# Two-layer hybrid transformer: SSD with attention, MLA, modulated norms, gated FFN

A Trainium2 kernel in Tile, and a series of changes to it. Each change is traced through the code, then its result is given.

The kernel runs a layer of SSD plus softmax attention with an FFN, then a layer of MLA with an FFN, on four latent and two context row tiles of 128 tokens. `WStream` loads weight pieces by DMA and splits each into a float32r `hi` and `lo` for TensorE, while `AdaStream` loads the modulation weights; both take slots of tag `f` (14 slots). Python generators interleave a main stream with side work through `drive`, which by default finishes the side work when the main stream ends. TensorE writes PSUM tiles whose names `ptags` maps to shared tags, ScalarE and VectorE evacuate them, and both with GpSimd normalise and split the results in SBUF. The framework orders reads and writes of tiles, and the order of first writes within a tag decides who gets the next free slot.

## The inputs

The reference program's inputs, by name, type and shape:

~~~text
x: float32 [1, 512, 1024]
c: float32 [1, 1024]
ctx: float32 [1, 256, 1024]
c_ctx: float32 [1024]
ada_w: float32 [2, 1024, 6144]
ada_b: float32 [2, 6144]
norm1_g: float32 [2, 1024]
norm2_g: float32 [2, 1024]
ffn_w_up: float32 [2, 1024, 5632]
ffn_w_down: float32 [2, 2816, 1024]
ab_w_in: float32 [1, 1024, 4640]
ab_w_out: float32 [1, 2048, 1024]
ssd_conv_w: float32 [1, 3, 2048]
ssd_conv_b: float32 [1, 2048]
ssd_a_log: float32 [1, 2, 16]
ssd_dt_bias: float32 [1, 2, 16]
ssd_d: float32 [1, 16]
ssd_norm_g: float32 [1, 1024]
att_q_g: float32 [1, 64]
att_k_g: float32 [1, 64]
mla_w_in: float32 [1, 1024, 672]
mla_q_norm_g: float32 [1, 384]
mla_w_uq: float32 [1, 384, 1536]
mla_kv_norm_g: float32 [1, 256]
mla_w_ukv: float32 [1, 256, 2048]
mla_w_o: float32 [1, 1024, 1024]
final_norm_g: float32 [1024]
~~~

## The kernel

This version passes the check below. Parts that the changes do not touch are left out, as marked.

~~~python
from contextlib import ExitStack
from itertools import islice
import numpy as np
import concourse.bass as bass
import concourse.tile as tile
from concourse import mybir
from concourse._compat import with_exitstack
F32 = mybir.dt.float32
F32R = mybir.dt.float32r
AF = mybir.ActivationFunctionType
ALU = mybir.AluOpType
AX = mybir.AxisListType
PSUM = bass.MemoryType.PSUM
DRAM = bass.MemoryType.DRAM
P = 128
D = 1024
KD = 8
NL = 4
NT = 6
TL = NL * P
TA = NT * P
HID = 2816
EPS = 1e-6
TP = 772
XBC0 = 1024
DT0 = 3072
Q0 = 3104
K0 = 4128
ADA_RATIO = 0.25
ADA_DVE = 0.14
Y_RATIO = 0.1
MLA_DELAY = 0
WO_AHEAD = 2
SPLIT_AHEAD = 4
LATE = 2
S_STEPS = 3.5
WA0 = 8
G1 = "b2"
G2 = "mm"
WRAW0 = 1
WHL0 = 1
NORM_DELAY = 0
SSD_STEPS = "s0 l00 s1 l01 s2 l10 s3 l11 s4 y0 l20 s5 l21 y1 l30 l31 y2 y3".split()
SSD_ORDER = ((4, 5, 0, 1, 2, 3), (5, 4, 3, 2, 1, 0))
FFN_PARTS = ((0, 1), (2, 3, 4), (5, 6, 7), (8, 9, 10))
MLA_SCALE = 96.0 ** -0.5
def r32(ap):
    return ap.bitcast(F32)
def tcol(t):
    o = t * P + (t >= NL)
    return slice(o, o + P)
def drive(main, side=None, ratio=1.0, rest=True):
    acc = 0.0
    for _ in main:
        if side is None:
            continue
        acc += ratio
        while acc >= 1.0:
            acc -= 1.0
            if next(side, "end") == "end":
                side = None
                break
    if side is not None and rest:
        for _ in side:
            pass
def chain(*gens):
    for g in gens:
        yield from g
class Halves:
    def __init__(self, src):
        self.src, self.shape = src.rearrange("p k (h s e) -> p k h s e", s=2, e=64), src.shape
    def load(self, nc, t):
        d = t.rearrange("p k (s h e) -> p k s h e", s=2, e=64)
        for k in range(self.shape[1]):
            for s in range(2):
                nc.sync.dma_start(d[:, k, s], self.src[:, k, :, s])
class WStream:
    def __init__(self, k, name):
        self.k, self.name = k, name
        self.plan = []
        self.raw, self.hl = {}, {}
        self.nd = self.ns = 0
        self.nraw, self.nhl = 2, 4
        self.live = 0
        self.pat = "P"
        self.stop = 1 << 30
    def add(self, srcs):
        i = len(self.plan)
        self.plan.extend(srcs)
        return list(range(i, len(self.plan)))
    def dma(self):
        src = self.plan[self.nd]
        t = self.k.f([P] + list(src.shape[1:]), F32, "wr")
        if isinstance(src, Halves):
            src.load(self.k.nc, t)
        else:
            self.k.nc.sync.dma_start(t, src)
        self.raw[self.nd] = t
        self.nd += 1
    def split(self):
# ... lines 101 to 106 left out
        lo = k.f(list(raw.shape), F32R, "wl")
        nc.scalar.activation(hi, raw, AF.Copy)
        eng = nc.gpsimd if self.pat[i % len(self.pat)] == "P" else nc.vector
        eng.tensor_tensor(lo, raw, r32(hi), op=ALU.subtract)
        self.hl[i] = (hi, lo)
        self.live += 1
        self.ns += 1
    def lim(self, nraw, nhl):
        self.nraw, self.nhl = nraw, nhl
        self.pump()
    def pump(self):
        while True:
            go = False
            while self.nd < min(len(self.plan), self.stop + self.nraw) and len(self.raw) < self.nraw:
                self.dma()
                go = True
            if self.ns < self.nd and self.live < self.nhl and self.ns < self.stop:
                self.split()
                go = True
            if not go:
                return
    def get(self, i):
        while self.ns <= i:
            self.split()
        return self.hl[i]
    def free(self, i):
        if i in self.hl:
            del self.hl[i]
            self.live -= 1
        self.pump()
class Kern:
    def __init__(self, ctx, tc, a, out, dbg=None):
        self.ctx, self.tc, self.nc, self.a, self.out = ctx, tc, tc.nc, a, out
        self.dbg = dbg or {}
        self.n = 0
        self.cp = ctx.enter_context(tc.tile_pool(name="cp", bufs=1))
        self.smp = ctx.enter_context(tc.tile_pool(name="smp", bufs=3))
        self.fp = ctx.enter_context(tc.tile_pool(name="fp", bufs=14))
        self.sp = ctx.enter_context(tc.tile_pool(name="sp", bufs=33))
        self.dp = ctx.enter_context(tc.tile_pool(name="dp", bufs=1, space=DRAM))
        self.pp = None
        self.ep = None
    def nm(self, s):
        self.n += 1
        return f"{s}{self.n}"
    def f(self, shape, dt=F32, name="f"):
        return self.fp.tile(shape, dt, tag="f", name=self.nm(name))
    def s(self, shape, dt=F32, name="s"):
        return self.sp.tile(shape, dt, tag="s", name=self.nm(name))
    def e(self, shape, dt=F32, name="e"):
        return self.ep.tile(shape, dt, tag="e", name=self.nm(name))
    def small(self, n, name="m"):
        return self.smp.tile([P, n], F32, tag=name, bufs=3, name=self.nm(name))
    def med(self, n, name):
        tag = self.mtags.get(name, name)
        return self.mp.tile([P, n], F32, tag=tag, bufs=self.mbufs[tag], name=self.nm(name))
    def meds(self, tags, **bufs):
        self.mtags, self.mbufs = tags, bufs
        return self.tc.tile_pool(name=self.nm("mp"), bufs=1)
    def c(self, shape, dt=F32, name="c"):
        return self.cp.tile(shape, dt, name=self.nm(name))
    def ps(self, name, shape):
        tag = self.ptags.get(name, name)
        if tag == "b2":
            t = self.pA.tile([P, 2, 512], F32, tag=tag, bufs=2, name=self.nm(name))
            return t if shape == [P, 2, 512] else t[:, 0, 0:shape[1]]
        return self.pp.tile(shape, F32, tag=tag, bufs=self.pbufs[tag], name=self.nm(name))
    def psum(self, tags, **bufs):
        self.ptags, self.pbufs = tags, bufs
        return self.tc.tile_pool(name=self.nm("pp"), bufs=1, space=PSUM)
    def dump(self, name, *pairs):
        if name in self.dbg:
            for dst, src in pairs:
                self.nc.sync.dma_start(dst(self.dbg[name]), src)
    def tr(self, out, in_, n=P):
        self.nc.tensor.transpose(out, in_, self.ident[:n, :n])
    def tr_r(self, out, in_, n=P):
        self.nc.tensor.transpose(out.bitcast(F32R), in_, self.identr[:n, :n])
    def rstd(self, ss, n, cols, name="rs"):
        nc = self.nc
        m = self.small(cols, name + "m")
        nc.vector.tensor_scalar(m, ss, 1.0 / n, EPS, op0=ALU.mult, op1=ALU.add)
        r = self.small(cols, name)
        nc.gpsimd.tensor_tensor(r, m, self.mhalf[:, 0:cols], op=ALU.pow)
        return r
    def piece(self, w, kt0, nk, c0, ncols):
        return w[kt0 * P:(kt0 + nk) * P, c0:c0 + ncols].rearrange("(k p) f -> p k f", p=P)
    def block_pieces(self, w, kt0, nk, c0, ncols, per):
        return [self.piece(w, kt0 + i, min(per, nk - i), c0, ncols) for i in range(0, nk, per)]
# ... lines 196 to 268 left out
    def setup3(self):
# ... lines 270 to 285 left out
        self.rB = None
    def ada(self, l, ch):
        nc = self.nc
        ps = self.ps("ada", [P, 256])
# ... lines 290 to 321 left out
    def ada_dve(self, l, ch, nv):
        nc = self.nc
        ids = self.ada_ids[l, ch]
        nh = len(ids) * nv // KD
        per = len(ids) // nh
        w = D // nh
        nj = 4 // nh
        for h in range(nh):
            acc = self.e([P, nv, w], F32, "acc")
            for n, i in enumerate(ids[h * per:(h + 1) * per]):
                raw = self.WA.raw_get(i)
                for kk in range(raw.shape[1]):
                    kt = n * raw.shape[1] + kk
                    for v in range(nv):
                        c = self.sst[:, kt, v:v + 1]
                        if kt:
                            nc.vector.scalar_tensor_tensor(acc[:, v], in0=raw[:, kk], scalar=c, in1=acc[:, v], op0=ALU.mult, op1=ALU.add)
                        else:
                            nc.vector.tensor_scalar(acc[:, v], raw[:, kk], c, None, op0=ALU.mult)
                    yield
                self.WA.raw_free(i)
            ps = self.ps("ada", [P, 256])
            for j in range(nj):
                for v in range(nv):
                    nc.tensor.matmul(ps[32 * j:32 * j + 32, :], self.one[:, 2 - v:34 - v], acc[:, v, j * 256:(j + 1) * 256],
                                     start=(v == 0), stop=(v == nv - 1))
            self.ada_fin(l, ch, ps, nv, h * nj, nj)
            yield
    def ada_fin(self, l, ch, ps, nv=2, j0=0, nj=4):
# ... lines 351 to 353 left out
        if ch in (2, 5):
# ... lines 355 to 359 left out
            for v in range(nv):
                row = self.dp.tile([4, 256], F32, name=self.nm("gd"))
# ... lines 362 to 376 left out
    def gate(self, l, ch, v):
        out = self.e([P, D], F32, "gate")
        self.nc.sync.dma_start(out, self.gd[l, ch, v].rearrange("j c -> (j c)").unsqueeze(0).broadcast_to([P, D]))
        return out
    def norm_half(self, xt, xn, s2, nb):
        c = slice(nb * 512, nb * 512 + 512)
        self.nc.scalar.activation(xn[:, c], xt[:, c], AF.Square, scale=D ** -0.5, accum_out=s2[:, nb:nb + 1])
    def rstd2(self, s2):
        nc = self.nc
        m = self.small(1, "rsm")
        nc.vector.tensor_scalar(m, s2[:, 0:1], s2[:, 1:2], EPS, op0=ALU.add, op1=ALU.add)
        r = self.small(1, "rs")
        nc.gpsimd.tensor_tensor(r, m, self.mhalf[:, 0:1], op=ALU.pow)
        return r
    def norm_b(self, xn, t, hi, lo, A, B):
        nc = self.nc
        for h in range(2):
# ... lines 394 to 408 left out
    def split(self, src, hi, lo, eng=None):
        nc = self.nc
        nc.scalar.activation(hi, src, AF.Copy)
        (eng or nc.gpsimd).tensor_tensor(lo, src, r32(hi), op=ALU.subtract)
    def pairtiles(self, n, name):
        return [self.s([P, TA], F32R, name + "h") for _ in range(n)], [self.s([P, TA], F32R, name + "l") for _ in range(n)]
    def gemm_t(self, hi, lo, k0, ids, tiles, ncols, evac, W=None, last_free=True):
        nc = self.nc
        W = W or self.W
# ... lines 418 to 439 left out
    def plan(self):
# ... lines 441 to 443 left out
        W = self.W
# ... lines 445 to 478 left out
    def plan_ffn(self, l):
        a, W, bp = self.a, self.W, self.block_pieces
        up, dn = a["ffn_w_up"][l], a["ffn_w_down"][l]
        pre = []
        for p, pairs in enumerate(FFN_PARTS):
            for j in pairs:
                gs = bp(up, 0, KD, 256 * j, 256, 4)
                self.i_up[l, j] = (pre + W.add(gs[len(pre):]), W.add(bp(up, 0, KD, HID + 256 * j, 256, 4)))
                pre = []
            if p + 1 < len(FFN_PARTS):
                pre = W.add(bp(up, 0, KD, 256 * FFN_PARTS[p + 1][0], 256, 4)[:1])
            self.i_dn[l, p] = [W.add(bp(dn, 2 * pairs[0], 2 * len(pairs), 512 * i, 512, 2)) for i in range(2)]
# ... lines 491 to 575 left out
    def dt_prep(self):
        nc = self.nc
        V = nc.vector
# ... lines 579 to 631 left out
    def conv_tile(self, ids, m0, ct):
        nc = self.nc
        V = nc.vector
# ... lines 635 to 686 left out
    def ssd(self, g):
        nc = self.nc
        V, G = nc.vector, nc.gpsimd
# ... lines 690 to 747 left out
        def inner(hh, dr):
# ... lines 749 to 754 left out
            L = self.s([P, NT, P], F32, "L")
# ... lines 756 to 765 left out
        def ydiag(hh):
            yd = self.ps("yd", [P, NT, 64])
            M, (pr, e) = Ms.pop((hh, 0)), divmod(hh, 2)
            del Ms[hh, 1]
            for c in range(NT):
                nc.tensor.matmul(yd[:, c, :], M[:, c, :], xk[pr][:, c, e * 64:e * 64 + 64], start=True, stop=True)
            yv = ys[pr][:, :, e * 64:e * 64 + 64]
            V.tensor_tensor(yv, yd, yv, op=ALU.add)
# ... lines 774 to 809 left out
    def rope_tables(self):
        nc, G = self.nc, self.nc.gpsimd
        raw = self.s([P, 2, NL, 64], F32, "rope")
        nc.sync.dma_start(raw, self.a["cst_rope"])
        self.rt = {}
        for key, g in (("q", self.qg), ("k", self.kg)):
            t = self.s([P, 2, NL, 64], F32, "rt")
            G.tensor_tensor(t[:, 0], raw[:, 0], g.unsqueeze(1).to_broadcast([P, NL, 64]), op=ALU.mult)
            G.tensor_tensor(t[:, 1, :, 0:32], raw[:, 1, :, 0:32], g[:, 32:64].unsqueeze(1).to_broadcast([P, NL, 32]), op=ALU.mult)
            G.tensor_tensor(t[:, 1, :, 32:64], raw[:, 1, :, 32:64], g[:, 0:32].unsqueeze(1).to_broadcast([P, NL, 32]), op=ALU.mult)
            self.rt[key] = (t, g)
    def head_norm(self, ps, t, nh, key, dst):
        nc, G = self.nc, self.nc.gpsimd
        sq = self.med(512, "sq")[:, 0:nh * 64]
        xg = self.e([P, nh, 64], F32, "xg")
        fl = xg.rearrange("p h e -> p (h e)")
        nc.scalar.activation(fl, ps, AF.Copy)
        nc.scalar.activation(sq, fl, AF.Square)
        ss = self.small(nh, "hs")
        nc.vector.tensor_reduce(ss, sq.rearrange("p (h e) -> p h e", h=nh), axis=AX.X, op=ALU.add)
        r = self.rstd(ss, 64, nh)
        nc.vector.tensor_tensor(xg, xg, r.unsqueeze(2).to_broadcast([P, nh, 64]), op=ALU.mult)
        tb, g = self.rt[key]
        if t >= NL:
            for j in range(nh // 2):
                G.tensor_tensor(dst[j][:, t, :].rearrange("p (h e) -> p h e", h=2), xg[:, 2 * j:2 * j + 2, :],
                                g.unsqueeze(1).to_broadcast([P, 2, 64]), op=ALU.mult)
            return
        x2 = self.e([P, nh, 64], F32, "xg2")
        for o in (0, 32):
            nc.vector.tensor_tensor(x2[:, :, o:o + 32], xg[:, :, 32 - o:64 - o],
                            tb[:, 1, t:t + 1, o:o + 32].to_broadcast([P, nh, 32]), op=ALU.mult)
        nc.vector.tensor_tensor(xg, xg, tb[:, 0, t:t + 1, :].to_broadcast([P, nh, 64]), op=ALU.mult)
        for j in range(nh // 2):
            G.tensor_tensor(dst[j][:, t, :].rearrange("p (h e) -> p h e", h=2), xg[:, 2 * j:2 * j + 2, :],
                            x2[:, 2 * j:2 * j + 2, :], op=ALU.add)
    def kv_gemm(self):
        nc = self.nc
        self.kt = [self.e([P, NT, P], F32, "k") for _ in range(2)]
        self.v = [self.e([P, NT, P], F32, "v") for _ in range(2)]
        def evac(t, ps):
            for j in range(2):
                nc.scalar.activation(self.v[j][:, t, :], ps[:, 256 + j * P:256 + (j + 1) * P], AF.Copy)
            self.head_norm(ps[:, 0:256], t, 4, "k", self.kt)
        yield from self.gemm_t(self.hi, self.lo, 0, self.i_kv, range(NT), 512, evac)
    def q_gemm(self, i):
        def evac(t, ps):
            if t == 0:
                for j in range(4):
                    self.qt[4 * i + j] = self.s([P, NT, P], F32, "q")
            self.head_norm(ps, t, 8, "q", self.qt[4 * i:4 * i + 4])
        yield from self.gemm_t(self.hi, self.lo, 0, self.i_q[i], range(NT), 512, evac)
    def stack(self, src, swap=False):
        nc = self.nc
        st = self.s([P, NT, 2, 64], F32R, "qs")
        nc.scalar.activation(st[:, :, 0, :], src, AF.Copy)
        nc.gpsimd.tensor_tensor(st[:, :, 1, :], src, r32(st[:, :, 0, :]), op=ALU.subtract)
        out = [self.stack_T(st)]
        if swap:
            s2 = self.s([P, NT, 2, 64], F32R, "qs")
            nc.gpsimd.tensor_tensor(s2[:, :, 0, :], src, r32(st[:, :, 0, :]), op=ALU.subtract)
            nc.scalar.activation(s2[:, :, 1, :], r32(st[:, :, 0, :]), AF.Copy)
            out.append(self.stack_T(s2))
        return out
    def stack_T(self, st):
        nc = self.nc
        o = self.s([P, TA], F32R, "qT")
        for t0, n in ((0, 4), (4, 2)):
            ps = self.ps("qTp", [P, n, P])
            for i in range(n):
                self.tr_r(ps[:, i, :], st[:, t0 + i].rearrange("p s e -> p (s e)"))
            dst = o[:, t0 * P:(t0 + n) * P]
            if t0:
                nc.scalar.activation(dst, ps.rearrange("p a b -> p (a b)"), AF.Copy)
            else:
                nc.vector.tensor_copy(dst, ps.rearrange("p a b -> p (a b)"))
        return o
    def attend_s(self, u):
        nc = self.nc
        m, tiles, nkt, k0, scale = u["m"], u["tiles"], u["nkt"], u["k0"], u["scale"]
        nb = 2 if nkt == 6 else 1
        w = nkt * P // nb
        u["p"] = {}
        u["sum"] = self.small(4, "su").rearrange("p (t a) -> p t a", t=2)
        for ti, t in enumerate(tiles):
            for a in range(2):
                sp = self.ps("S", [P, 2, 512])
                for hf in range(nb):
                    u["scores"](a, t, sp[:, hf, 0:w], k0 * P + hf * w, w)
                nm = self.small(1, "nm")
                nc.vector.tensor_reduce(nm, sp[:, 0:nb, 0:w], axis=AX.XY, op=ALU.max)
                nc.vector.tensor_scalar(nm, nm, -scale, None, op0=ALU.mult)
                p = u["ptile"]()
                nc.scalar.activation(p[:, 0:nkt * P].rearrange("p (a b) -> p a b", a=nb), sp[:, 0:nb, 0:w], AF.Exp,
                                     bias=nm, scale=scale, accum_out=u["sum"][:, ti, a:a + 1])
                u["p"][a, ti] = p
                yield
    def attend_v(self, u):
        nc = self.nc
        nkt, k0, pt = u["nkt"], u["k0"], u["p"]
        rc = self.small(4, "rc").rearrange("p (t a) -> p t a", t=2)
        nc.vector.reciprocal(rc, u["sum"])
        rs = self.med(256, "rs")
        late = u.get("late")
        if not late:
            row = self.dp.tile([2, 2, P], F32, name=self.nm("rd"))
            nc.sync.dma_start(row.rearrange("t a q -> q t a"), rc)
            for a in range(2):
                nc.sync.dma_start(rs[64 * a:64 * a + 64, :].rearrange("p (t q) -> p t q", t=2),
                                  row[:, a, :].unsqueeze(0).broadcast_to([64, 2, P]))
        pts = []
        for cp in range(nkt // 2):
            t4 = self.f([P, 2, 2, 256], F32, "PT")
            for a in range(2):
                ps = self.ps("PTp", [P, 2, 256])
                for c in range(2):
                    for ti in range(2):
                        kc = 2 * cp + c
                        self.tr(ps[:, c, ti * P:(ti + 1) * P], pt[a, ti][:, kc * P:(kc + 1) * P])
                if a:
                    nc.vector.tensor_copy(t4[:, a], ps)
                else:
                    nc.scalar.activation(t4[:, a], ps, AF.Copy)
                yield
            pts.append(t4)
        if late:
            rb = self.med(256, "rb").rearrange("p (t a e) -> p t a e", t=2, a=2)
            nc.gpsimd.tensor_copy(rb, rc.unsqueeze(3).to_broadcast([P, 2, 2, 64]))
        bank = self.ps("O", [P, 2, 256])
        o, R = bank[:, 0, :], bank[:, 1, :]
        for kc in range(nkt):
            for a in range(2):
                nc.tensor.matmul(o[64 * a:64 * a + 64, :], u["v"](a, k0 + kc), pts[kc // 2][:, a, kc % 2, :],
                                 start=(kc == 0), stop=(kc == nkt - 1))
            if kc % 2 and kc < nkt - 1:
                yield
        if late:
            for ti in range(2):
                self.tr(R[:, ti * P:(ti + 1) * P], rb[:, ti].rearrange("p a e -> p (a e)"))
            nc.scalar.activation(rs, R, AF.Copy)
        u["out"](o, rs)
        yield
    def attend_all(self, units):
        prev = None
        for u in units[len(units) - LATE:]:
            u["late"] = True
        for u in units + [None]:
            if u is not None and "prep" in u:
                yield from u["prep"]()
            live = []
            if u is not None:
                live.append([0, S_STEPS, self.attend_s(u)])
                if "side" in u:
                    live.append([0, u["nside"], u["side"]()])
            if prev is not None:
                live.append([0, 3 * prev["nkt"] // 2 + 1, self.attend_v(prev)])
            while live:
                x = min(live, key=lambda x: (x[0] + 0.5) / x[1])
                x[0] += 1
                if next(x[2], "end") == "end":
                    live.remove(x)
                else:
                    yield
            prev = u
    def attention0(self):
        self.oh, self.ol = [None] * 8, [None] * 8
        kst, qst = {}, {}
        def prep(m):
            kv = m // 2
            if m % 2 == 0:
                kst[kv] = self.stack(self.kt[kv // 2][:, :, (kv % 2) * 64:(kv % 2) * 64 + 64], True)
                yield
            qst[m] = []
            for a in range(2):
                qst[m] += self.stack(self.qt[m][:, :, a * 64:a * 64 + 64])
                yield
            self.oh[m], self.ol[m] = self.s([P, TA], F32R, "oh"), self.s([P, TA], F32R, "ol")
        def unit(m, tiles, nkt, k0):
            kv = m // 2
            def out(o, R):
                d = slice(tiles[0] * P, tiles[0] * P + 256)
                of = self.med(256, "of")
                self.nc.vector.tensor_tensor(of, o, R, op=ALU.mult)
                self.split(of, self.oh[m][:, d], self.ol[m][:, d])
            def scores(a, t, out, c0, w):
                for i in range(2):
                    self.nc.tensor.matmul(out, qst[m][a][:, t * P:(t + 1) * P], kst[kv][i][:, c0:c0 + w],
                                          start=(i == 0), stop=(i == 1))
            return {"m": m, "tiles": tiles, "nkt": nkt, "k0": k0, "scale": 1.0, "scores": scores,
                    "v": lambda a, c: self.v[kv // 2][:, c, (kv % 2) * 64:(kv % 2) * 64 + 64],
                    "out": out, "ptile": lambda: self.e([P, TA], F32, "Pm")}
        units = []
        for m in range(8):
            us = [unit(m, (0, 1), 6, 0), unit(m, (4, 5), 2, 4), unit(m, (2, 3), 6, 0)]
            if m == 0:
                us[0]["prep"] = lambda: prep(0)
            if m < 7:
                us[1]["side"], us[1]["nside"] = lambda m=m: prep(m + 1), 3
            units += us
        yield from self.attend_all(units)
        self.kt = self.v = None
    def split_o(self, ms):
        for m in ms:
            h, l = self.s([P, TL], F32R, "oh"), self.s([P, TL], F32R, "ol")
            self.split(self.ot[m], h, l, self.nc.vector if m % 2 else self.nc.gpsimd)
            self.ot[m] = None
            self.oh[m], self.ol[m] = h, l
            yield
    def add_gated(self, t, nb, ps, gate):
        nc = self.nc
        tmp = self.med(512, "gt")
        c = slice(nb * 512, nb * 512 + 512)
        nc.vector.tensor_tensor(tmp, ps, gate[0 if t < NL else 1][:, c], op=ALU.mult)
        (nc.vector if nb else nc.gpsimd).tensor_tensor(self.x[t][:, c], self.x[t][:, c], tmp, op=ALU.add)
    def out_gemm(self, hi, lo, k0, ids2, tiles, gate, after=None):
        pend = []
        def evac(nb):
            def f(t, ps):
                self.add_gated(t, nb, ps, gate)
                if after:
                    g = after(t, nb)
                if after and nb:
                    pend.append(g)
                    while len(pend) > NORM_DELAY:
                        pend.pop(0)()
            return f
        if after:
            for t in tiles:
                for nb in range(2):
                    yield from self.gemm_t(hi, lo, k0, ids2[nb], [t], 512, evac(nb), last_free=t == tiles[-1])
        else:
            for nb in range(2):
                yield from self.gemm_t(hi, lo, k0, ids2[nb], tiles, 512, evac(nb))
        while pend:
            pend.pop(0)()
    def begin_norm(self, l, ch):
        self.nh, self.nl = self.pairtiles(KD, "h")
        live = {}
        def after(t, nb):
            v = 0 if t < NL else 1
            if nb == 0:
                live[t] = self.f([P, D], F32, "xn") if t % 3 else self.e([P, D], F32, "xn"), self.small(2, "s2")
            xn, s2 = live[t]
            self.norm_half(self.x[t], xn, s2, nb)
            if nb == 0:
                return None
            del live[t]
            self.nc.scalar.activation(xn, self.x[t], AF.Copy, scale=self.rstd2(s2))
            return lambda: self.norm_b(xn, t, self.nh, self.nl, self.mod[l][:, ch + 1, v, :], self.mod[l][:, ch, v, :])
        return after
    def ffn(self, l, nt, gate, after):
# ... lines 1061 to 1065 left out
        def free(ids):
            for i in ids:
                self.W.free(i)
        def act(gu, gc):
            sg = self.s([P, TA], F32, "sg")
            nc.scalar.activation(sg[:, 0:TL], gu[:, 0, :], AF.Silu)
            nc.vector.tensor_tensor(sg[:, 0:TL], sg[:, 0:TL], gu[:, 1, :], op=ALU.mult)
            if gc is not None:
                nc.scalar.activation(sg[:, TL:TA], gc[:, 0, :], AF.Silu)
                nc.vector.tensor_tensor(sg[:, TL:TA], sg[:, TL:TA], gc[:, 1, :], op=ALU.mult)
            h, lo = self.s([P, TA], F32R, "hh"), self.s([P, TA], F32R, "hl")
            self.split(sg[:, 0:w], h[:, 0:w], lo[:, 0:w])
            hh.append(h)
            hl.append(lo)
        def up(gu, gc, ids2, m, x):
            outs = [(gu[:, x, :], 0, TL)] + ([(gc[:, x, :], TL, TA)] if gc is not None else [])
            return self.mm_w(outs, ids2[x], m * P)
# ... lines 1083 to 1121 left out
    def cq_at(self, s, i, t):
        return self.cqT[s][t // 2][:, i, (t % 2) * P:(t % 2 + 1) * P]
    def mla_in(self):
        nc = self.nc
        V = nc.vector
# ... lines 1127 to 1142 left out
            def fin():
                pT = self.ps("mT", [P, k, P])
                for i in range(k):
                    self.tr(pT[:, i, :], xc[:, i * P:(i + 1) * P])
                hf = self.med(512, "hf")
                for i in range(k):
                    V.tensor_scalar(hf[:, i * P:(i + 1) * P], pT[:, i, :], g[:, i:i + 1], None, op0=ALU.mult)
                    self.split(hf[:, i * P:(i + 1) * P], dst(0, i, t), dst(1, i, t))
            return fin
        def ckv(s, i, t):
            return self.ckvT[s][i][:, t * P:(t + 1) * P]
        def evac1(t, ps):
            while len(pend) > MLA_DELAY:
                pend.pop(0)()
            nc.scalar.activation(self.kpe[:, t, :], ps[:, 256:288], AF.Copy)
            pend.append(norm(t, ps[:, 0:256], 256, self.mkvg, ckv))
        def evac2(t, ps):
            while len(pend) > MLA_DELAY:
                pend.pop(0)()
            pend.append(norm(t, ps, 384, self.mqg, self.cq_at))
# ... lines 1163 to 1189 left out
    def fill(self, n):
        for x in range(2):
            self.nc.vector.tensor_copy(self.kb[n][x][64:96, :], self.kb[0][x][64:96, :])
    def switch(self):
        self.pb.close()
        self.pp = self.pb.enter_context(self.psum({"S": "b2", "PTp": "b1", "O": "b1", "mTp": "b1", "mT": "b1", "g": "b1", "gv": "b1"}, b1=4))
# ... lines 1196 to 1213 left out
        def evac_q(t, ps):
            pv = ps.rearrange("p (h e) -> p h e", h=4)
            qd = q96[t // 2][:, t % 2]
            nc.scalar.activation(qd[:, :, 0:64], pv[:, :, 0:64], AF.Copy)
            t2 = self.med(P, "qp2").rearrange("p (h e) -> p h e", h=4)
            sn, cs = self.mrt[:, 1, t:t + 1], self.mrt[:, 0, t:t + 1]
            for o in (0, 16):
                nc.vector.tensor_tensor(t2[:, :, o:o + 16], pv[:, :, 80 - o:96 - o], sn[:, :, o:o + 16].to_broadcast([P, 4, 16]), op=ALU.mult)
            nc.vector.tensor_tensor(qd[:, :, 64:96], pv[:, :, 64:96], cs.to_broadcast([P, 4, 32]), op=ALU.mult)
            nc.gpsimd.tensor_tensor(qd[:, :, 64:96], qd[:, :, 64:96], t2, op=ALU.add)
# ... lines 1224 to 1248 left out
    def mla_units(self):
        nc = self.nc
        st, ob = {}, [None]
        def prep(m):
            g, pr = m // 2, m % 2
            q96 = self.mq[g]
            QT = []
            for a in range(2):
# ... lines 1257 to 1259 left out
                for t in range(NL):
                    self.tr(ps[:, t, :], q96[t // 2][:, t % 2, 2 * pr + a, :])
                fl = ps.rearrange("p a b -> p (a b)")
                nc.scalar.activation(h, fl, AF.Copy)
                nc.vector.tensor_tensor(l, fl, r32(h), op=ALU.subtract)
                yield
                QT.append((h, l))
            if m == 1:
                self.fill(2)
# ... lines 1269 to 1273 left out
        def unit(m, tiles):
            g, pr = m // 2, m % 2
            def scores(a, t, out, c0, w):
                KT, QT = st[m]
                (qh, ql), (kh, kl) = QT[a], KT[a]
                d, c = slice(t * P, (t + 1) * P), slice(c0, c0 + w)
                nc.tensor.matmul(out, qh[:, d], kh[:, c], start=True, stop=False)
                nc.tensor.matmul(out, qh[:, d], kl[:, c], start=False, stop=False)
                nc.tensor.matmul(out, ql[:, d], kh[:, c], start=False, stop=True)
            return {"m": m, "tiles": tiles, "nkt": 6, "k0": 0, "scale": MLA_SCALE, "scores": scores,
                    "v": lambda a, c: self.mv[g][c // 3][:, c % 3, 2 * pr + a, :],
                    "out": lambda o, R: nc.vector.tensor_tensor(self.ot[m][:, tiles[0] * P:tiles[0] * P + 256], o, R, op=ALU.mult),
                    "ptile": lambda: self.s([P, TA], F32, "Pm")}
        units = []
        for m in range(8):
            us = [unit(m, (0, 1)), unit(m, (2, 3))]
# ... lines 1290 to 1297 left out
            else:
                us[0]["side"], us[0]["nside"] = lambda m=m: chain(self.mla_keys(m + 1), *([self.mla_v(m // 2 + 1)] if m < 6 else []), prep(m + 1)), 8
                if m < 6:
                    us[1]["side"], us[1]["nside"] = lambda m=m: chain(self.mla_q(m // 2 + 1)), 12
            units += us
        return units
    def run(self):
        nc, a, ctx = self.nc, self.a, self.ctx
        self.plan()
        W = self.W
        self.setup()
        self.yd = self.dp.tile([TA, D], F32, name="yscr")
# ... lines 1310 to 1312 left out
        self.ep = ea.enter_context(self.tc.tile_pool(name="ea", bufs=12))
        self.mp = ea.enter_context(self.meds({"zt": "th", "sq": "th", "junk": "th", "hf": "th", "mr": "yt", "br": "yt", "selw": "yt", "rb": "yt", "of": "hn", "rs": "hn"},
                                             th=2, yt=2, hn=4))
        with self.psum({"ada": "sg", "vt": "tk", "xps": "st", "adaT": "tk", "dtT": "tk", "acs": "tk", "acsp": "tk",
                        "cbp": "st", "yd": "st", "g": "cl", "qTp": "tk"}, cl=2, cc=1, sg=2, st=2, tk=1) as self.pp:
            self.first_h()
            W.lim(2, 5)
            x0 = self.xbc(0)
            for _ in range(4):
                next(x0)
            self.dt_prep()
            drive(x0)
            for g in range(3):
                drive(self.xbc(g + 1), self.ssd(g), 0.9)
            W.lim(2, 4)
            W.pat = "PV"
            drive(self.z_gemm(0), self.ssd(3), 0.6)
            drive(self.z_gemm(1))
            W.stop = self.i_wo[1][0][0] + 1
            self.rope_tables()
            drive(self.kv_gemm())
            drive(self.q_gemm(0))
            att = self.attention0()
            drive(self.q_gemm(1), islice(att, 3), 0.25, False)
            self.hi = self.lo = None
        self.pA = ctx.enter_context(self.tc.tile_pool(name="pA", bufs=1, space=PSUM))
        with self.psum({"S": "b2", "PTp": "pt", "O": "o", "qTp": "pt", "ada": "ad", "adaT": "ad", "nT": "o"},
                       pt=2, o=1, ad=1) as self.pp:
            self.WA.stop = 6 * KD
            def ahead():
                W.stop = self.i_wo[1][0][0] + WO_AHEAD
                W.pump()
                yield
            ada = chain(*[self.ada(0, c) for c in (2, 3, 4, 5)], ahead())
            next(ada)
            drive(att, ada, ADA_RATIO)
        ea.close()
        self.ep = ctx.enter_context(self.tc.tile_pool(name="eb", bufs=9))
        self.mp = ctx.enter_context(self.meds({"mc": "gt", "kp2": "hf", "qp2": "hf", "rb": "gt", "rs": "gt", "mr": "gt", "br": "hf"}, hf=2, gt=2))
        self.phase_b()
    def load_y(self):
        self.yT = self.pairtiles(KD, "Y")
        yt = []
        for t in range(NT + 1):
            if t < NT:
                yt.append(self.f([P, D], F32, "yr"))
                self.nc.sync.dma_start(yt[t], self.yd[t * P:(t + 1) * P, :])
            if t:
                self.norm_b(yt[t - 1], t - 1, *self.yT, self.ssdg, None)
                yt[t - 1] = None
            yield
    def phase_b(self):
        nc, a, W = self.nc, self.a, self.W
        mix = lambda: self.psum({"S": "b2", "gu": "b2", "gc": "tp", "gps": "tp", "nT": "tp",
                                 "mT": "tp", "gv": "tp", "g": "mm", "ada": "mm", "adaT": "tp"}, mm=2, tp=2)
        pb = self.pb = ExitStack()
        self.pp = pb.enter_context(mix())
        gate = [self.gate(0, 2, v) for v in range(2)]
        W.stop = 1 << 30
        W.lim(2, 4)
        self.x = []
        for t in range(NT):
            xt = self.e([P, D], F32, "x")
            nc.sync.dma_start(xt, a["x"][0, t * P:(t + 1) * P, :] if t < NL else a["ctx"][0, (t - NL) * P:(t - NL + 1) * P, :])
            self.x.append(xt)
        self.ptags["g"] = G1
        drive(self.out_gemm(self.oh, self.ol, 0, self.i_wo[1], (0, 1, 4, 5, 2, 3), gate), self.load_y(), Y_RATIO)
        self.ptags["g"] = "mm"
        self.oh = self.ol = None
        W.lim(2, 5)
        drive(self.out_gemm(*self.yT, 0, self.i_wo[0], range(NT), gate))
        drive(self.out_gemm(*self.yT, 4, self.i_wo[2], range(NT), gate, self.begin_norm(0, 3)))
        self.yT = None
        self.dumpx("x1")
        gate = [self.gate(0, 5, v) for v in range(2)]
        W.lim(2, 5)
        self.WA.n, self.WA.stop = 2, 12 * KD
        drive(self.ffn(0, NT, gate, lambda: self.begin_norm(1, 0)),
              chain(*[self.ada_dve(1, c, 2 if c < 2 else 1) for c in range(6)]), ADA_DVE)
        self.dumpx("x2")
        self.mv, self.mq, self.ot, self.oh, self.ol = {}, {}, [None] * 8, [None] * 8, [None] * 8
        W.lim(2, 4)
        W.stop = self.i_mo[0][0][0] + 1
        drive(self.mla_in())
        W.lim(2, 2)
        v0 = self.mla_v(0)
        drive(islice(v0, 6), None)
        self.switch()
        drive(chain(v0, self.kpe_T(), self.mla_keys(0), self.mla_q(0)))
        drive(self.attend_all(self.mla_units()))
        pb.close()
        self.pp = pb.enter_context(mix())
        W.stop = 1 << 30
        drive(self.split_o(range(SPLIT_AHEAD, 8)))
        W.lim(2, 5)
        gate = [self.gate(1, 2, 0)]
        self.ptags["g"] = G2
        drive(self.out_gemm(self.oh, self.ol, 0, self.i_mo[0], range(NL), gate))
        self.ptags["g"] = "mm"
        drive(self.out_gemm(self.oh, self.ol, 4, self.i_mo[1], range(NL), gate, self.begin_norm(1, 3)))
        self.oh = self.ol = None
        self.dumpx("x3")
        W.lim(1, 6)
        gate = [self.gate(1, 5, 0)]
        drive(self.ffn(1, NL, gate, self.final))
        pb.close()
    def final(self):
        nc = self.nc
        fg = self.e([P, D], F32, "fg")
        nc.sync.dma_start(fg, self.a["final_norm_g"].unsqueeze(0).broadcast_to([P, D]))
        live = {}
        def after(t, nb):
            if nb == 0:
                live[t] = self.e([P, D], F32, "xn"), self.small(2, "s2")
            xn, s2 = live[t]
            self.norm_half(self.x[t], xn, s2, nb)
            lo, up = slice(0, 512), slice(512, D)
            r = self.rstd2(s2) if nb else None
            c = up if nb else lo
            nc.vector.tensor_tensor(xn[:, c], self.x[t][:, c], fg[:, c], op=ALU.mult)
            if nb == 0:
                return None
            del live[t]
            nc.scalar.activation(xn[:, lo], xn[:, lo], AF.Copy, scale=r)
            nc.sync.dma_start(self.out[0, t * P:(t + 1) * P, lo], xn[:, lo])
            nc.vector.tensor_scalar(xn[:, up], xn[:, up], r, None, op0=ALU.mult)
            nc.sync.dma_start(self.out[0, t * P:(t + 1) * P, up], xn[:, up])
            return lambda: None
        return after
    def dumpx(self, name):
        if name in self.dbg:
            for t in range(NT):
                self.nc.sync.dma_start(self.dbg[name][t * P:(t + 1) * P, :], self.x[t])
class AdaStream:
    def __init__(self, k):
        self.k, self.plan, self.raw, self.nd, self.n, self.stop = k, [], {}, 0, 3, 2 * KD
    def add(self, srcs):
        i = len(self.plan)
        self.plan.extend(srcs)
        return list(range(i, len(self.plan)))
    def prefetch(self, n):
        while self.nd < self.stop and len(self.raw) < n:
            t = self.k.f([P] + list(self.plan[self.nd].shape[1:]), F32, "wa")
            self.k.nc.sync.dma_start(t, self.plan[self.nd])
            self.raw[self.nd] = t
            self.nd += 1
    def raw_get(self, i):
        self.prefetch(self.n)
        return self.raw[i]
    def raw_free(self, i):
        del self.raw[i]
        self.prefetch(self.n)
@with_exitstack
def hybrid_kernel(ctx: ExitStack, tc: tile.TileContext, a, out, dbg=None):
    Kern(ctx, tc, a, out, dbg).run()
TCKW = {"schedule_with_timeline_sim": True}
_INS = ['x', 'c', 'ctx', 'c_ctx', 'ada_w', 'ada_b', 'norm1_g', 'norm2_g', 'ffn_w_up', 'ffn_w_down', 'ab_w_in',
        'ab_w_out', 'ssd_conv_w', 'ssd_conv_b', 'ssd_a_log', 'ssd_dt_bias', 'ssd_d', 'ssd_norm_g', 'att_q_g',
        'att_k_g', 'mla_w_in', 'mla_q_norm_g', 'mla_w_uq', 'mla_kv_norm_g', 'mla_w_ukv', 'mla_w_o', 'final_norm_g']
def rope(n_freq):
    f32 = np.float32
    tok = np.arange(TL)
    row, col = (tok // 64).astype(f32), (tok % 64).astype(f32)
    inv = (f32(10000.0) ** (-np.arange(n_freq, dtype=f32) / f32(n_freq))).astype(f32)
    ang = np.concatenate([row[:, None] * inv, col[:, None] * inv], axis=-1).astype(f32)
    cs, sn = np.cos(ang), np.sin(ang)
    t = np.stack([np.concatenate([cs, cs], -1), np.concatenate([-sn, sn], -1)], 0).astype(f32)
    return np.ascontiguousarray(t.reshape(2, NL, P, 4 * n_freq).transpose(2, 0, 1, 3))
def constants():
    i = np.arange(P)
    tri = np.stack([i[:, None] <= i[None, :], i[:, None] >= i[None, :], np.ones((P, P), bool)], 1)
    sel = np.concatenate([np.eye(32, dtype=np.float32)] * 2, 0)
    return {"cst_ident": np.eye(P, dtype=np.float32), "cst_tri": tri.astype(np.float32),
            "cst_sel": sel,
            "cst_rope": rope(16), "cst_mrope": rope(8)}
def kernel(**inputs):
# ... lines 1489 to 1494 left out
    for n, v in arrays.items():
        ap = nc.dram_tensor(n, v.shape, mybir.dt.from_np(v.dtype), kind="ExternalInput").ap()
        aps[n[3:-5] if n.startswith("in_") else n] = ap
    out = nc.dram_tensor("out_0_dram", (1, TL, D), F32, kind="ExternalOutput").ap()
    with tile.TileContext(nc, schedule_with_timeline_sim=True) as tc:
        hybrid_kernel(tc, aps, out)
    r = _run(nc, [arrays], core_ids=[0])
    return r.results[0]["out_0_dram"]
~~~

## The check

Each version is built for the chip and then run in the instruction-level simulator with its race detector on. The run must end, and the outputs must be finite and agree with the reference within bounds. A version can fail by a data race (a PSUM bank conflict among them), a semaphore race, a deadlock, NaN or inf, wrong values, a read of memory that it has not written, or a refusal by the build. The simulator fills memory that was never written with NaN and refuses most reads of bytes that still belong to an earlier tile. Tile gives a tile its slot at its first write; tiles of one tag take their slots in the order in which the code first writes them, while other ready work may be reordered; a deadlock over slots is found when the kernel is built.

## Change 1, to the kernel above

~~~diff
--- before.py
+++ after.py
@@ -1426,17 +1426,13 @@
                 live[t] = self.e([P, D], F32, "xn"), self.small(2, "s2")
             xn, s2 = live[t]
             self.norm_half(self.x[t], xn, s2, nb)
-            lo, up = slice(0, 512), slice(512, D)
-            r = self.rstd2(s2) if nb else None
-            c = up if nb else lo
-            nc.vector.tensor_tensor(xn[:, c], self.x[t][:, c], fg[:, c], op=ALU.mult)
             if nb == 0:
                 return None
             del live[t]
-            nc.scalar.activation(xn[:, lo], xn[:, lo], AF.Copy, scale=r)
-            nc.sync.dma_start(self.out[0, t * P:(t + 1) * P, lo], xn[:, lo])
-            nc.vector.tensor_scalar(xn[:, up], xn[:, up], r, None, op0=ALU.mult)
-            nc.sync.dma_start(self.out[0, t * P:(t + 1) * P, up], xn[:, up])
+            r = self.rstd2(s2)
+            for c in (slice(0, 512), slice(512, D)):
+                nc.vector.scalar_tensor_tensor(xn[:, c], in0=self.x[t][:, c], scalar=r, in1=fg[:, c], op0=ALU.mult, op1=ALU.mult)
+                nc.sync.dma_start(self.out[0, t * P:(t + 1) * P, c], xn[:, c])
             return lambda: None
         return after
     def dumpx(self, name):
~~~

In `final`, the two-stage scaling of each row tile is replaced by one `scalar_tensor_tensor` per half, both issued at `nb == 1`, each followed by its store. Two things are to be checked: whether both halves of `xn` have their `norm_half` squares fully overwritten before the stores read them, and whether `self.x[t][:, 0:512]`, `fg` and `r` hold their final values when the fused operations read them.

`norm_half` writes its squares into `xn[:, c]` with `c = slice(nb * 512, nb * 512 + 512)`: columns 0 to 511 at `nb == 0` and 512 to 1023 at `nb == 1`. Both calls precede the new loop in code, and `slice(0, 512)` and `slice(512, D)` cover the same 1024 columns. Each fused operation writes over ScalarE's squares in the same tile, so it is ordered after them, and each store reads the columns that the line above it wrote. No square reaches `self.out`.

`add_gated` writes only the 512 columns of its own `nb`, so the half of `self.x[t]` that was squared at `nb == 0` still stands at `nb == 1`. `fg` is loaded once, before `after` is returned, and is not written again. `rstd2(s2)` follows both `accum_out` sums, so `r` is the factor of the whole row. `in0` and `in1` start at partition 0, and `r` is a per-partition scalar. Each half receives `x * r * fg`, the same three factors in another order, and no tile is added to tag `e`.

Verdict: it passes the check.

Result: the version passed the check.

## Change 2, to the kernel above

~~~diff
--- before.py
+++ after.py
@@ -1336,7 +1336,7 @@
             drive(self.q_gemm(1), islice(att, 3), 0.25, False)
             self.hi = self.lo = None
         self.pA = ctx.enter_context(self.tc.tile_pool(name="pA", bufs=1, space=PSUM))
-        with self.psum({"S": "b2", "PTp": "pt", "O": "o", "qTp": "pt", "ada": "ad", "adaT": "ad", "nT": "o"},
+        with self.psum({"S": "b2", "PTp": "pt", "O": "o", "qTp": "pt", "ada": "ad", "adaT": "o", "nT": "o"},
                        pt=2, o=1, ad=1) as self.pp:
             self.WA.stop = 6 * KD
             def ahead():
@@ -1412,7 +1412,7 @@
         drive(self.out_gemm(self.oh, self.ol, 4, self.i_mo[1], range(NL), gate, self.begin_norm(1, 3)))
         self.oh = self.ol = None
         self.dumpx("x3")
-        W.lim(1, 6)
+        W.lim(2, 5)
         gate = [self.gate(1, 5, 0)]
         drive(self.ffn(1, NL, gate, self.final))
         pb.close()
~~~

The change moves `adaT` from PSUM tag `ad` to tag `o` during attention, and replaces `W.lim(1, 6)` with `W.lim(2, 5)` before the last `ffn`. Two things are to be checked: whether every `adaT` and `O` tile can obtain the single `o` slot in code order, and whether the `raw`, `hi` and `lo` tiles open in that `ffn` fit the 14 slots of tag `f`.

`ada_dve` is printed whole: it opens `ada` and hands it to `ada_fin` in a plain call. The map `mix` lists `adaT` beside it, so `adaT` is taken to live inside `ada_fin`, which, called plainly, cannot yield; the defaults in the signature of `ada_fin`, which `ada_dve` does not use, fit a call from the `ada` of attention. `attend_v` does yield between its `O` matmuls, so an `adaT` can be queued behind an open `O`. The rest of that `O` reads `pts`, the values, `rs` and, in late units, `rb`; none of them comes from `ada`, so `O` is finished, read by `u["out"]` and let go. In the other direction no `attend_v` line falls between the first write and the last read of an `adaT`, so the next `O` waits only for earlier work. Tag `ad` keeps `ada` alone.

`W.lim(2, 5)` allows 2 raws and 5 pairs: 2 + 10 = 12 slots of tag `f`. A forced split in `get` opens two more while its raw is still read, which makes 14. `ffn(0)` already runs a list made by the same `plan_ffn` under `W.lim(2, 5)` in the passing kernel, with the `wa` tiles of `WA.n = 2` and an `xn` in the same tag. `drive` has finished all `WA` pieces with `ffn(0)`, `final` takes `xn` from `self.e`, and `act` takes its tiles from `self.s`. The 14 slots suffice.

Verdict: it passes the check.

Result: the version passed the check.

## Change 3, on top of change 1

~~~diff
--- before.py
+++ after.py
@@ -28,12 +28,10 @@
 K0 = 4128
 ADA_RATIO = 0.25
 ADA_DVE = 0.14
-Y_RATIO = 0.1
+Y_RATIO = 0.07
 MLA_DELAY = 0
 WO_AHEAD = 2
 SPLIT_AHEAD = 4
-LATE = 2
-S_STEPS = 3.5
 WA0 = 8
 G1 = "b2"
 G2 = "mm"
@@ -907,16 +905,6 @@
     def attend_v(self, u):
         nc = self.nc
         nkt, k0, pt = u["nkt"], u["k0"], u["p"]
-        rc = self.small(4, "rc").rearrange("p (t a) -> p t a", t=2)
-        nc.vector.reciprocal(rc, u["sum"])
-        rs = self.med(256, "rs")
-        late = u.get("late")
-        if not late:
-            row = self.dp.tile([2, 2, P], F32, name=self.nm("rd"))
-            nc.sync.dma_start(row.rearrange("t a q -> q t a"), rc)
-            for a in range(2):
-                nc.sync.dma_start(rs[64 * a:64 * a + 64, :].rearrange("p (t q) -> p t q", t=2),
-                                  row[:, a, :].unsqueeze(0).broadcast_to([64, 2, P]))
         pts = []
         for cp in range(nkt // 2):
             t4 = self.f([P, 2, 2, 256], F32, "PT")
@@ -932,9 +920,10 @@
                     nc.scalar.activation(t4[:, a], ps, AF.Copy)
                 yield
             pts.append(t4)
-        if late:
-            rb = self.med(256, "rb").rearrange("p (t a e) -> p t a e", t=2, a=2)
-            nc.gpsimd.tensor_copy(rb, rc.unsqueeze(3).to_broadcast([P, 2, 2, 64]))
+        rc = self.small(4, "rc").rearrange("p (t a) -> p t a", t=2)
+        nc.vector.reciprocal(rc, u["sum"])
+        rb = self.med(256, "rb").rearrange("p (t a e) -> p t a e", t=2, a=2)
+        nc.gpsimd.tensor_copy(rb, rc.unsqueeze(3).to_broadcast([P, 2, 2, 64]))
         bank = self.ps("O", [P, 2, 256])
         o, R = bank[:, 0, :], bank[:, 1, :]
         for kc in range(nkt):
@@ -943,22 +932,20 @@
                                  start=(kc == 0), stop=(kc == nkt - 1))
             if kc % 2 and kc < nkt - 1:
                 yield
-        if late:
-            for ti in range(2):
-                self.tr(R[:, ti * P:(ti + 1) * P], rb[:, ti].rearrange("p a e -> p (a e)"))
-            nc.scalar.activation(rs, R, AF.Copy)
+        for ti in range(2):
+            self.tr(R[:, ti * P:(ti + 1) * P], rb[:, ti].rearrange("p a e -> p (a e)"))
+        rs = self.med(256, "rs")
+        nc.scalar.activation(rs, R, AF.Copy)
         u["out"](o, rs)
         yield
     def attend_all(self, units):
         prev = None
-        for u in units[len(units) - LATE:]:
-            u["late"] = True
         for u in units + [None]:
             if u is not None and "prep" in u:
                 yield from u["prep"]()
             live = []
             if u is not None:
-                live.append([0, S_STEPS, self.attend_s(u)])
+                live.append([0, 4, self.attend_s(u)])
                 if "side" in u:
                     live.append([0, u["nside"], u["side"]()])
             if prev is not None:
@@ -1336,7 +1323,7 @@
             drive(self.q_gemm(1), islice(att, 3), 0.25, False)
             self.hi = self.lo = None
         self.pA = ctx.enter_context(self.tc.tile_pool(name="pA", bufs=1, space=PSUM))
-        with self.psum({"S": "b2", "PTp": "pt", "O": "o", "qTp": "pt", "ada": "ad", "adaT": "ad", "nT": "o"},
+        with self.psum({"S": "b2", "PTp": "pt", "O": "o", "qTp": "pt", "ada": "ad", "adaT": "o", "nT": "o"},
                        pt=2, o=1, ad=1) as self.pp:
             self.WA.stop = 6 * KD
             def ahead():
@@ -1385,7 +1372,7 @@
         self.yT = None
         self.dumpx("x1")
         gate = [self.gate(0, 5, v) for v in range(2)]
-        W.lim(2, 5)
+        W.lim(2, 6)
         self.WA.n, self.WA.stop = 2, 12 * KD
         drive(self.ffn(0, NT, gate, lambda: self.begin_norm(1, 0)),
               chain(*[self.ada_dve(1, c, 2 if c < 2 else 1) for c in range(6)]), ADA_DVE)
@@ -1412,7 +1399,7 @@
         drive(self.out_gemm(self.oh, self.ol, 4, self.i_mo[1], range(NL), gate, self.begin_norm(1, 3)))
         self.oh = self.ol = None
         self.dumpx("x3")
-        W.lim(1, 6)
+        W.lim(2, 6)
         gate = [self.gate(1, 5, 0)]
         drive(self.ffn(1, NL, gate, self.final))
         pb.close()
~~~

Every attention unit now broadcasts its reciprocals through `rb` and PE transposes, `adaT` moves to tag `o`, pacing constants change, and both `ffn` calls run under `W.lim(2, 6)`. Two things are to be checked: whether the `W` tiles, the `WA` tiles and `xn` open together in `ffn(0)` fit the 14 `f` slots, and whether `adaT` and `O` can take turns in the single `o` slot.

`pump` loads until `len(self.raw)` is 2 and splits until `live` is 6, and a split opens one `hi` and one `lo`. In tag `f` that is 2 + 2 × 6 = 14, every slot. `free` calls `pump`, so a piece given up in code is replaced at once; with `W.stop = 1 << 30` the stream runs on into weights that `mla_in` reads. `ada_dve` takes `wa` tiles from the same tag.

Its first `wa` load in `prefetch` is a fifteenth tile. The fourteen are let go only through the GEMMs of `ffn(0)`, where the last readers of the first pair's pieces write the second `gc`, tag `tp`. The pending `adaT` tile has the earlier turn in `tp`; it needs `ada`, whose matmul reads `acc`, and `acc` needs that `wa`. The circle is closed, and the build deadlocks.

`O` reads nothing that `ada` makes, so an `adaT` queued behind it waits only for matmuls that can proceed. `ffn(1)` has no `wa` beside its 14.

Verdict: it deadlocks.

Result: the version deadlocked.

~~~text
DeadlockException: Deadlock detected!
Tile wa1868_8708 (needed by I-8709, InstDMACopy from kernel.py::1439) is waiting for a slot of tag 'f' of pool 'fp' (bufs=14); all of that tag's slots are held by wh1756_8160, wh1837_8577, wh1840_8589, wh1847_8608, wh1850_8620, wh1862_8675, wl1757_8161, wl1838_8578, wl1841_8590, wl1848_8609, wl1851_8621, wl1863_8676, wr1852_8624, wr1864_8679.
If the tiles on a line above must be live at the same time, raise bufs= for their tag or give some of them another tag.
  line 1482, in kernel: with tile.TileContext(nc, schedule_with_timeline_sim=True) as tc:
~~~

## Change 4, to the kernel above

~~~diff
--- before.py
+++ after.py
@@ -28,12 +28,10 @@
 K0 = 4128
 ADA_RATIO = 0.25
 ADA_DVE = 0.14
-Y_RATIO = 0.1
+Y_RATIO = 0.07
 MLA_DELAY = 0
 WO_AHEAD = 2
 SPLIT_AHEAD = 4
-LATE = 2
-S_STEPS = 3.5
 WA0 = 8
 G1 = "b2"
 G2 = "mm"
@@ -907,16 +905,6 @@
     def attend_v(self, u):
         nc = self.nc
         nkt, k0, pt = u["nkt"], u["k0"], u["p"]
-        rc = self.small(4, "rc").rearrange("p (t a) -> p t a", t=2)
-        nc.vector.reciprocal(rc, u["sum"])
-        rs = self.med(256, "rs")
-        late = u.get("late")
-        if not late:
-            row = self.dp.tile([2, 2, P], F32, name=self.nm("rd"))
-            nc.sync.dma_start(row.rearrange("t a q -> q t a"), rc)
-            for a in range(2):
-                nc.sync.dma_start(rs[64 * a:64 * a + 64, :].rearrange("p (t q) -> p t q", t=2),
-                                  row[:, a, :].unsqueeze(0).broadcast_to([64, 2, P]))
         pts = []
         for cp in range(nkt // 2):
             t4 = self.f([P, 2, 2, 256], F32, "PT")
@@ -932,9 +920,10 @@
                     nc.scalar.activation(t4[:, a], ps, AF.Copy)
                 yield
             pts.append(t4)
-        if late:
-            rb = self.med(256, "rb").rearrange("p (t a e) -> p t a e", t=2, a=2)
-            nc.gpsimd.tensor_copy(rb, rc.unsqueeze(3).to_broadcast([P, 2, 2, 64]))
+        rc = self.small(4, "rc").rearrange("p (t a) -> p t a", t=2)
+        nc.vector.reciprocal(rc, u["sum"])
+        rb = self.med(256, "rb").rearrange("p (t a e) -> p t a e", t=2, a=2)
+        nc.gpsimd.tensor_copy(rb, rc.unsqueeze(3).to_broadcast([P, 2, 2, 64]))
         bank = self.ps("O", [P, 2, 256])
         o, R = bank[:, 0, :], bank[:, 1, :]
         for kc in range(nkt):
@@ -943,22 +932,20 @@
                                  start=(kc == 0), stop=(kc == nkt - 1))
             if kc % 2 and kc < nkt - 1:
                 yield
-        if late:
-            for ti in range(2):
-                self.tr(R[:, ti * P:(ti + 1) * P], rb[:, ti].rearrange("p a e -> p (a e)"))
-            nc.scalar.activation(rs, R, AF.Copy)
+        for ti in range(2):
+            self.tr(R[:, ti * P:(ti + 1) * P], rb[:, ti].rearrange("p a e -> p (a e)"))
+        rs = self.med(256, "rs")
+        nc.scalar.activation(rs, R, AF.Copy)
         u["out"](o, rs)
         yield
     def attend_all(self, units):
         prev = None
-        for u in units[len(units) - LATE:]:
-            u["late"] = True
         for u in units + [None]:
             if u is not None and "prep" in u:
                 yield from u["prep"]()
             live = []
             if u is not None:
-                live.append([0, S_STEPS, self.attend_s(u)])
+                live.append([0, 4, self.attend_s(u)])
                 if "side" in u:
                     live.append([0, u["nside"], u["side"]()])
             if prev is not None:
@@ -1336,7 +1323,7 @@
             drive(self.q_gemm(1), islice(att, 3), 0.25, False)
             self.hi = self.lo = None
         self.pA = ctx.enter_context(self.tc.tile_pool(name="pA", bufs=1, space=PSUM))
-        with self.psum({"S": "b2", "PTp": "pt", "O": "o", "qTp": "pt", "ada": "ad", "adaT": "ad", "nT": "o"},
+        with self.psum({"S": "b2", "PTp": "pt", "O": "o", "qTp": "pt", "ada": "ad", "adaT": "o", "nT": "o"},
                        pt=2, o=1, ad=1) as self.pp:
             self.WA.stop = 6 * KD
             def ahead():
@@ -1427,12 +1414,12 @@
             xn, s2 = live[t]
             self.norm_half(self.x[t], xn, s2, nb)
             lo, up = slice(0, 512), slice(512, D)
-            r = self.rstd2(s2) if nb else None
             c = up if nb else lo
             nc.vector.tensor_tensor(xn[:, c], self.x[t][:, c], fg[:, c], op=ALU.mult)
             if nb == 0:
                 return None
             del live[t]
+            r = self.rstd2(s2)
             nc.scalar.activation(xn[:, lo], xn[:, lo], AF.Copy, scale=r)
             nc.sync.dma_start(self.out[0, t * P:(t + 1) * P, lo], xn[:, lo])
             nc.vector.tensor_scalar(xn[:, up], xn[:, up], r, None, op0=ALU.mult)
~~~

Every attention unit now broadcasts its reciprocals through `rb` and PE transposes instead of a DRAM round trip, `adaT` moves to tag `o`, pacing constants change, and `final` computes `r` later. Two things are to be checked: whether `adaT` and `O` can take turns in the single `o` slot while `ada` interleaves with `attend_v`, and whether `rb` and `rs` always obtain slots in their shared `med` tags.

`attend_v` writes `rb`, opens `bank` and issues the first four `O` matmuls without a `yield`. `ada_dve`, printed whole, opens `ada` and calls `ada_fin` plainly, and `mix` lists `adaT` beside it; so `adaT` is taken to live in `ada_fin`, which cannot yield. Each such call therefore stands before both `rb` and `O`, or after both. Before, `O` waits for earlier work. After, `adaT` waits for an `O` that needs only `pts`, values, `rb` and `rs`. A matmul that starts a group clears bits over the whole bank on the 32-partition quadrants it writes, as the Trainium skill's PSUM page states, and the transposes into `R` may do the same, but they follow `stop=(kc == nkt - 1)`, so no group is open.

In attention `rb` is of tag `yt` (2 slots), with the same order against `ada_fin`, so the two tags cannot be held crosswise. `rs` and `of` share `hn` (4) and end with `out`. In `phase_b` both use `gt` (2): `rs` is written from `R` after the transposes have read `rb`. `attend_all` runs one `attend_v` at a time, so the next `rb` waits only for reads earlier in code. `load_y` holds at most two `yr` tiles beside the 2 + 8 of `W.lim(2, 4)`, 12 of the 14 slots of tag `f`, so a lower `Y_RATIO` leaves room. `r` in `final` is still computed at `nb == 1`.

Verdict: it passes the check.

Result: the version passed the check.

## Change 5, on top of change 4

~~~diff
--- before.py
+++ after.py
@@ -1372,7 +1372,7 @@
         self.yT = None
         self.dumpx("x1")
         gate = [self.gate(0, 5, v) for v in range(2)]
-        W.lim(2, 5)
+        W.lim(2, 6)
         self.WA.n, self.WA.stop = 2, 12 * KD
         drive(self.ffn(0, NT, gate, lambda: self.begin_norm(1, 0)),
               chain(*[self.ada_dve(1, c, 2 if c < 2 else 1) for c in range(6)]), ADA_DVE)
@@ -1399,7 +1399,7 @@
         drive(self.out_gemm(self.oh, self.ol, 4, self.i_mo[1], range(NL), gate, self.begin_norm(1, 3)))
         self.oh = self.ol = None
         self.dumpx("x3")
-        W.lim(1, 6)
+        W.lim(2, 6)
         gate = [self.gate(1, 5, 0)]
         drive(self.ffn(1, NL, gate, self.final))
         pb.close()
@@ -1420,10 +1420,9 @@
                 return None
             del live[t]
             r = self.rstd2(s2)
-            nc.scalar.activation(xn[:, lo], xn[:, lo], AF.Copy, scale=r)
-            nc.sync.dma_start(self.out[0, t * P:(t + 1) * P, lo], xn[:, lo])
-            nc.vector.tensor_scalar(xn[:, up], xn[:, up], r, None, op0=ALU.mult)
-            nc.sync.dma_start(self.out[0, t * P:(t + 1) * P, up], xn[:, up])
+            for c in (slice(0, 512), slice(512, D)):
+                nc.vector.scalar_tensor_tensor(xn[:, c], in0=self.x[t][:, c], scalar=r, in1=fg[:, c], op0=ALU.mult, op1=ALU.mult)
+                nc.sync.dma_start(self.out[0, t * P:(t + 1) * P, c], xn[:, c])
             return lambda: None
         return after
     def dumpx(self, name):
~~~

Both `ffn` calls now run under `W.lim(2, 6)`, and `final` scales each half of `xn` with one `scalar_tensor_tensor` from `self.x[t]`, `r` and `fg`. Two things are to be checked: whether the `W` tiles, the `WA` tiles and `xn` open together in `ffn(0)` fit the 14 slots of tag `f`, and whether each stored half of `xn` holds the product of all three factors.

Under `W.lim(2, 6)` `pump` keeps 2 raws and 6 split pairs, each pair a `hi` and a `lo` of tag `f`: 2 + 12 = 14 tiles for 14 slots. `WA.n` asks for 2 more from that tag, and `begin_norm` for an `xn` when `t % 3` is not zero. `free` refills through `pump`, and `W.stop` is `1 << 30`, so when `ffn(0)` ends all fourteen tiles are weights for `mla_in` and what follows it.

The first `wa` DMA in `prefetch` needs one of the fourteen that the stream holds when `ffn(0)` starts. They are released only by the GEMMs of `ffn(0)`, where the last readers of the first pair's weights write the second `gc`, of tag `tp`. An `adaT` tile stands before it in `tp`; it needs `ada`, whose matmul needs `acc`, which needs the `wa` that has no slot. Nothing in this circle can start, so the build deadlocks.

In `final` the earlier `self.x[t] * fg` is still written, but the fused operation overwrites each half with `self.x[t] * r * fg` before its store, so the stored products are complete.

Verdict: it deadlocks.

Result: the version deadlocked.

~~~text
DeadlockException: Deadlock detected!
Tile wa1868_8708 (needed by I-8709, InstDMACopy from kernel.py::1442) is waiting for a slot of tag 'f' of pool 'fp' (bufs=14); all of that tag's slots are held by wh1756_8160, wh1837_8577, wh1840_8589, wh1847_8608, wh1850_8620, wh1862_8675, wl1757_8161, wl1838_8578, wl1841_8590, wl1848_8609, wl1851_8621, wl1863_8676, wr1852_8624, wr1864_8679.
If the tiles on a line above must be live at the same time, raise bufs= for their tag or give some of them another tag.
  line 1485, in kernel: with tile.TileContext(nc, schedule_with_timeline_sim=True) as tc:
~~~
